# Cross-partition maxima of the layer-1 weight units through PSUM, with the work around the layer boundary reordered

A Trainium2 kernel in Tile, reviewed for correctness before it was run.

## The reference

~~~python
import jax, jax.numpy as jnp
from jax import lax
import numpy as np
D_MODEL = 1024
BATCH = 1
SEQ = 1024
DEPTH = 2
N_MIXERS = 2
N_A = (DEPTH + 1) // 2
N_B = DEPTH // 2
N_META = 16
EXPAND = 2
E_CONV = EXPAND * D_MODEL
CONV_WIDTH = 3
E_MLSTM = EXPAND * D_MODEL
N_HEADS = 4
DV = E_MLSTM // N_HEADS
DK = DV // 2
QK = N_HEADS * DK
CHUNK = 64
RMS_EPS = 1e-6
kernel_name = "hybrid_shortconv_mlstm_interleaved"
def _rmsnorm(x, w):
    xf = x.astype(jnp.float32)
    y = xf * lax.rsqrt(jnp.mean(xf * xf, axis=-1, keepdims=True) + RMS_EPS)
    return (y * w.astype(jnp.float32)).astype(x.dtype)
def _short_conv_mixer(u, w_in, w_conv, w_out):
    proj = u @ w_in
    b_gate, c_gate, xin, z = jnp.split(proj, 4, axis=-1)
    y = lax.conv_general_dilated(
        c_gate * xin, w_conv[:, None, :].astype(u.dtype),
        window_strides=(1,), padding=[(CONV_WIDTH - 1, 0)],
        dimension_numbers=("NWC", "WIO", "NWC"), feature_group_count=E_CONV)
    return (jax.nn.silu(z) * b_gate * y) @ w_out
def _mlstm_chunk(carry, inp):
    c_state, n_state, m_state = carry
    q, k, v, logi, logf = inp
    L = q.shape[-2]
    b = jnp.cumsum(logf, axis=-1)
    causal = jnp.tril(jnp.ones((L, L), dtype=bool))
    log_d = jnp.where(causal, b[..., :, None] - b[..., None, :] + logi[..., None, :], -jnp.inf)
    log_inter = b + m_state[..., None]
    m_row = jnp.maximum(log_inter, jnp.max(log_d, axis=-1))
    d = jnp.exp(log_d - m_row[..., None])
    inter = jnp.exp(log_inter - m_row)
    s = jnp.einsum("bhtd,bhsd->bhts", q, k) * d
    num = jnp.einsum("bhts,bhsv->bhtv", s, v) + inter[..., None] * jnp.einsum("bhtd,bhdv->bhtv", q, c_state)
    den = jnp.sum(s, axis=-1) + inter * jnp.einsum("bhtd,bhd->bht", q, n_state)
    h = num / jnp.maximum(jnp.abs(den), jnp.exp(-m_row))[..., None]
    log_w = b[..., -1:] - b + logi
    m_new = jnp.maximum(b[..., -1] + m_state, jnp.max(log_w, axis=-1))
    decay = jnp.exp(b[..., -1] + m_state - m_new)
    w = jnp.exp(log_w - m_new[..., None])
    c_new = decay[..., None, None] * c_state + jnp.einsum("bhs,bhsd,bhsv->bhdv", w, k, v)
    n_new = decay[..., None] * n_state + jnp.einsum("bhs,bhsd->bhd", w, k)
    return (c_new, n_new, m_new), h
def _mlstm_mixer(u, w_in, gate_b, head_norm_w, w_out):
    bsz, T, _ = u.shape
    proj = u @ w_in
    q, k, v, o, z, g = jnp.split(
        proj, [QK, 2 * QK, 2 * QK + E_MLSTM, 2 * QK + 2 * E_MLSTM, 2 * QK + 3 * E_MLSTM], axis=-1)
    g = g.astype(jnp.float32) + gate_b.astype(jnp.float32)
    logi = jnp.transpose(g[..., :N_HEADS], (0, 2, 1))
    logf = jnp.transpose(jax.nn.log_sigmoid(g[..., N_HEADS:]), (0, 2, 1))
    def heads(a, dh):
        return a.astype(jnp.float32).reshape(bsz, T, N_HEADS, dh).transpose(0, 2, 1, 3)
    q = heads(q, DK) * (DK ** -0.5)
    k = heads(k, DK)
    v = heads(v, DV)
    seqs = (q, k, v, logi, logf)
    def chunks(a):
        real = a[:, :, N_META:]
        nc = real.shape[2] // CHUNK
        return jnp.moveaxis(real.reshape(bsz, N_HEADS, nc, CHUNK, *real.shape[3:]), 2, 0)
    carry0 = (jnp.zeros((bsz, N_HEADS, DK, DV), jnp.float32),
              jnp.zeros((bsz, N_HEADS, DK), jnp.float32),
              jnp.zeros((bsz, N_HEADS), jnp.float32))
    carry, h_meta = _mlstm_chunk(carry0, tuple(a[:, :, :N_META] for a in seqs))
    _, h_real = lax.scan(_mlstm_chunk, carry, tuple(chunks(a) for a in seqs))
    h_real = jnp.moveaxis(h_real, 0, 2).reshape(bsz, N_HEADS, T - N_META, DV)
    h = jnp.concatenate([h_meta, h_real], axis=2).transpose(0, 2, 1, 3)
    h = h * lax.rsqrt(jnp.mean(h * h, axis=-1, keepdims=True) + RMS_EPS)
    h = h * head_norm_w.astype(jnp.float32).reshape(N_HEADS, DV)
    h = h.reshape(bsz, T, E_MLSTM).astype(u.dtype) * jax.nn.sigmoid(o) * jax.nn.silu(z)
    return h @ w_out
def setup_inputs(seed: int = 0) -> dict:
    key = jax.random.key(seed)
    ks = jax.random.split(key, 12)
    f32 = jnp.float32
    x = jax.random.normal(ks[0], (BATCH, SEQ, D_MODEL), f32)
    meta_tokens = jax.random.normal(ks[1], (N_META, D_MODEL), f32)
    norm_w = 1.0 + 0.05 * jax.random.normal(ks[2], (DEPTH, D_MODEL), f32)
    conv_in_w = jax.random.normal(ks[3], (N_A, D_MODEL, 4 * E_CONV), f32) * D_MODEL ** -0.5
    conv_w = jax.random.normal(ks[4], (N_A, CONV_WIDTH, E_CONV), f32) * CONV_WIDTH ** -0.5
    conv_out_w = jax.random.normal(ks[5], (N_A, E_CONV, D_MODEL), f32) * E_CONV ** -0.5
    n_in = 2 * QK + 3 * E_MLSTM + 2 * N_HEADS
    mlstm_in_w = jax.random.normal(ks[6], (N_B, D_MODEL, n_in), f32) * D_MODEL ** -0.5
    i_bias = 0.1 * jax.random.normal(ks[7], (N_B, N_HEADS), f32)
    f_bias = jnp.linspace(3.0, 6.0, N_HEADS, dtype=f32)[None, :] + 0.1 * jax.random.normal(ks[8], (N_B, N_HEADS), f32)
    mlstm_gate_b = jnp.concatenate([i_bias, f_bias], axis=-1)
    mlstm_head_norm_w = 1.0 + 0.05 * jax.random.normal(ks[9], (N_B, E_MLSTM), f32)
    mlstm_out_w = jax.random.normal(ks[10], (N_B, E_MLSTM, D_MODEL), f32) * E_MLSTM ** -0.5
    final_norm_w = 1.0 + 0.05 * jax.random.normal(ks[11], (D_MODEL,), f32)
    return {"x": x, "meta_tokens": meta_tokens, "norm_w": norm_w, "conv_in_w": conv_in_w,
            "conv_w": conv_w, "conv_out_w": conv_out_w, "mlstm_in_w": mlstm_in_w,
            "mlstm_gate_b": mlstm_gate_b, "mlstm_head_norm_w": mlstm_head_norm_w,
            "mlstm_out_w": mlstm_out_w, "final_norm_w": final_norm_w}
def reference(x, meta_tokens, norm_w, conv_in_w, conv_w, conv_out_w, mlstm_in_w,
              mlstm_gate_b, mlstm_head_norm_w, mlstm_out_w, final_norm_w):
    bsz = x.shape[0]
    meta = jnp.broadcast_to(meta_tokens.astype(x.dtype)[None], (bsz, N_META, D_MODEL))
    h = jnp.concatenate([meta, x], axis=1)
    for i in range(DEPTH):
        u = _rmsnorm(h, norm_w[i])
        j = i // N_MIXERS
        if i % N_MIXERS == 0:
            h = h + _short_conv_mixer(u, conv_in_w[j], conv_w[j], conv_out_w[j])
        else:
            h = h + _mlstm_mixer(u, mlstm_in_w[j], mlstm_gate_b[j], mlstm_head_norm_w[j], mlstm_out_w[j])
    h = _rmsnorm(h, final_norm_w)
    return h[:, N_META:]
_drawn_inputs = setup_inputs
def setup_inputs(seed=0):
    import zlib
    import numpy as np
    out = dict(_drawn_inputs(seed))
    spreads = {}
    factors = {'mlstm_head_norm_w': 4.128}
    for name, (base, spread) in spreads.items():
        noise = np.random.default_rng([zlib.crc32(name.encode()), seed]).standard_normal(out[name].shape)
        drawn = base * np.exp(spread * noise) if base else spread * noise
        out[name] = __import__('jax').numpy.asarray(drawn.astype(out[name].dtype))
    for name, factor in factors.items():
        out[name] = (out[name] * factor).astype(out[name].dtype)
    return out
~~~

## The kernel before

This version passed the check below.

Parts that the change does not touch are left out, as marked.

~~~python
from contextlib import ExitStack
from copy import copy
from functools import partial
import concourse.bass as bass
import concourse.tile as tile
from concourse import bass_isa, mybir
from concourse._compat import with_exitstack
F32 = mybir.dt.float32
F16 = mybir.dt.float16
I32 = mybir.dt.int32
AF = mybir.ActivationFunctionType
ALU = mybir.AluOpType
AX = mybir.AxisListType
PSUM = bass.MemoryType.PSUM
DRAM = bass.MemoryType.DRAM
P = 128
D = 1024
KT = D // P
NMETA = 16
SEQ = 1024
TOK = NMETA + SEQ
TH = TOK // 2
NJ = 16
NG = 4
NH = 4
DV = 512
NC = 4
CHUNK = SEQ // NC
EPS = 1e-6
HALF = 512
RISE = 18
SPLIT0 = ((slice(0, 264), slice(264, 528)), (slice(528, 784), slice(784, 1040)))
SPLIT1 = tuple(tuple(slice(NMETA + p * 512 + i * 256, NMETA + p * 512 + (i + 1) * 256) for i in range(2)) for p in range(2))
WT = 12
UT = 7
QKV_SCALE = 2.0 ** -16
TINY = 2.0 ** -100
OPS = ("P1", "P2", "P6", "P5", "P7", "P3", "P4")
PASSES = ((0, 0), (0, 1), (1, 0))
# ... lines 40 to 42 left out
def trunk(ctx, tc, hx, wci, wco, wqk, wv, woz, wg, wmo, cw, nw, gb, hnw, fnw, out):
    nc = tc.nc
    const = ctx.enter_context(tc.tile_pool(name="const", bufs=1))
    small = ctx.enter_context(tc.tile_pool(name="small", bufs=4))
    wraw = ctx.enter_context(tc.tile_pool(name="wraw", bufs=3))
    wsum = ctx.enter_context(tc.tile_pool(name="wsum", bufs=2))
    whl = ctx.enter_context(tc.tile_pool(name="whl", bufs=5))
    big = ctx.enter_context(tc.tile_pool(name="big", bufs=1))
    bounce = ctx.enter_context(tc.tile_pool(name="bounce", bufs=4, space=DRAM))
    spreading = {}
    class Largest:
        def __init__(self, mx, name, k=1, by_dram=False):
            if mx.shape[1] > k:
                m1 = small.tile([P, 2], F32, tag="m1", name=f"m0_{name}")[:, :k]
# ... lines 57 to 59 left out
            for i in range(k):
# ... lines 61 to 63 left out
                else:
                    row = bounce.tile([1, P], F32, tag="row", name=f"row_{name}_{i}")
                    nc.sync.dma_start(row.rearrange("o (p n) -> (o p) n", n=1), mx[:, i : i + 1])
                    t = spreading["pool"].tile([P, P], F32, tag="all", name=f"all_{name}_{i}")
                    nc.sync.dma_start(t, row.partition_broadcast(P))
                self.all.append(t)
        def get(self):
            m1 = small.tile([P, 2], F32, tag="m1", name=f"m1_{self.name}")[:, : len(self.all)]
# ... lines 72 to 74 left out
    def exponent(mx, name):
        m1 = (mx if isinstance(mx, Largest) else Largest(mx, name)).get()
        nc.vector.tensor_scalar(out=m1, in0=m1, scalar1=TINY, scalar2=None, op0=ALU.max)
        e = small.tile([P, 1], I32, tag="e", name=f"e_{name}")
        nc.vector.tensor_scalar(out=e, in0=m1.bitcast(I32), scalar1=0x7F800000, scalar2=None, op0=ALU.bitwise_and)
        return e
    def block_scale(mx, t, name):
        e = exponent(mx, name)
        s = small.tile([P, 1], F32, tag="s", name=f"s_{name}", bufs=8)
        inv = small.tile([P, 1], F32, tag="inv", name=f"inv_{name}", bufs=8)
        nc.vector.tensor_scalar(out=s.bitcast(I32), in0=e, scalar1=-1.0, scalar2=float((254 + t) << 23), op0=ALU.mult, op1=ALU.add)
        nc.vector.tensor_scalar(out=inv.bitcast(I32), in0=e, scalar1=float(t << 23), scalar2=None, op0=ALU.subtract)
        return s, inv
    def times(a, b, name, tag="ds"):
        t = small.tile([P, 1], F32, tag=tag, name=name, bufs=8)
# ... lines 90 to 102 left out
                (eng or nc.vector).tensor_tensor(out=lo, in0=raw, in1=hi, op=ALU.subtract)
            else:
                nc.vector.scalar_tensor_tensor(out=lo, in0=raw, scalar=s, in1=hi, op0=ALU.mult, op1=ALU.subtract)
    class Unit:
        def __init__(self, src, name, a21=False, layer=None, plain=False):
            self.src, self.name, self.a21, self.layer, self.plain, self.left = src, name, a21, layer, plain, 5
            self.ops, self.r, self.mx, self.rooms, self.sums, self.raws, self.seen = {}, None, None, {}, [], None, set()
        def put(self, raw, names, tag, only=("hi", "lo")):
            n = raw.shape[1]
            if tag not in self.rooms:
                self.rooms[tag] = tuple(whl.tile([P, 2, 512], F16, tag=x, name=f"{x}{tag}_{self.name}") for x in ("whi", "wlo"))
            t = self.rooms[tag]
            split(pair(t, slice(None), slice(0, n)), raw, self.s, only=only)
            for i, x in enumerate(names):
                self.ops[x] = pair(t, slice(None), i)
        def load(self, which=(0, 1)):
            self.r = self.r or [None, None]
            for i in which:
                r = self.raws[i] if self.raws else wraw.tile([P, 2, 512], F32, tag="raw", name=f"r{i}_{self.name}")
                nc.sync.dma_start(r, self.src[:, 2 * i : 2 * i + 2])
                self.r[i] = r
        def largest(self, which=(0, 1)):
            if self.mx is None:
                self.mx = small.tile([P, 2], F32, tag="mx", name=f"mx_{self.name}")
            for i in which:
                absmax(self.mx[:, i : i + 1], self.r[i].rearrange("p a b -> p (a b)"))
            self.found(which)
        def found(self, which):
            self.seen |= set(which)
            if len(self.seen) == self.mx.shape[1]:
                self.top = Largest(self.mx, self.name, by_dram=self.raws is not None)
        def largest_in(self, *quarters):
            if self.mx is None:
                self.mx = small.tile([P, 4], F32, tag="mx4", name=f"mx_{self.name}", bufs=1)
            for i in quarters:
                absmax(self.mx[:, i : i + 1], self.r[i // 2][:, i % 2, :])
            self.found(quarters)
        def scales(self):
            self.s, self.inv = block_scale(self.top, WT, self.name)
            if self.layer is not None:
                self.ds = times(self.inv, inv_u[self.layer], f"ds_{self.name}")
        def sum(self, i):
            (a11, a12), (a21, a22) = ([r[:, x, :] for x in range(2)] for r in self.r)
            if i % 2 == 0:
                self.sums.append(wsum.tile([P, 2, 512], F32, tag="sum", name=f"s{i}_{self.name}"))
            t = self.sums[i // 2]
            s1, s2 = self.sums[0][:, 1, :], self.sums[0][:, 0, :]
            o, a, b, op = ((s1, a21, a22, ALU.add), (s2, s1, a11, ALU.subtract), (t[:, 0, :], a11, a21, ALU.subtract), (t[:, 1, :], a12, s2, ALU.subtract))[i]
            nc.gpsimd.tensor_tensor(out=o, in0=a, in1=b, op=op)
        def operands(self, step, *only):
            only = only or ("hi", "lo")
            if step == "a":
                self.put(self.r[0], ("P1", "P2"), step, only)
            elif step == "b":
                self.put(self.sums[0], ("P6", "P5"), step, only)
            elif step == "c":
                self.put(self.sums[1], ("P7", "P3"), step, only)
            elif self.a21:
                self.put(self.r[1], ("A21", "P4"), step, only)
            else:
                self.put(self.r[1][:, 1:2, :], ("P4",), step, only)
        def stages(self):
            if self.plain:
                for stage in (self.load, self.largest, self.scales):
                    stage()
                    yield
# ... lines 169 to 173 left out
            if self.r is None:
                self.load()
            if self.mx is None:
                self.largest()
            self.scales()
            for i in range(4):
                self.sum(i)
            yield
            for step in "abcd":
                self.operands(step)
                yield
    class GateUnit:
        def __init__(self, src, name):
            self.src, self.name, self.left = src, name, 2
        def stages(self):
            raw = wraw.tile([P, 2, 512], F32, tag="raw", name=f"raw_{self.name}")[:, 0, :]
            nc.sync.dma_start(raw, self.src)
            mx = small.tile([P, 2], F32, tag="mx", name=f"mx_{self.name}")[:, 0:1]
            absmax(mx, raw)
            self.s, self.inv = block_scale(mx, WT, self.name)
            yield
            self.w = whl.tile([P, 2, 512], F16, tag="whi", name=f"whl_{self.name}").rearrange("p a (k c) -> p (a k) c", c=128)
            split((self.w[:, :, 0:64], self.w[:, :, 64:128]), raw.rearrange("p (k c) -> p k c", c=64), self.s)
            yield
    units = {}
    order = []
    def announce(key, unit, by_steps=True):
        units[key] = unit
# ... lines 202 to 221 left out
    class Operands:
        def __init__(self, groups, spare=None, s=None, t1=0):
            self.first = t1
            self.q = [list(q) + [None] for q, _ in groups]
            for q, t in zip(self.q, spare or [q[3] for q in self.q]):
# ... lines 227 to 229 left out
        def hi(self, x, i, gs=None):
            for g in gs or range(len(self.q)):
                o, q = self.dst[g][x][0], self.q[g][i]
                if self.s is None:
# ... lines 234 to 288 left out
    for j in range(NJ):
        announce(f"xc{j}", Unit(wci[2 * j], f"xc{j}", layer=0, plain=j == 0))
        announce(f"zb{j}", Unit(wci[2 * j + 1], f"zb{j}", layer=0))
        G = j // 4 - 1
# ... lines 293 to 311 left out
    h = big.tile([P, KT, TOK], F32, name="h")
    nw_sb = const.tile([P, 2, KT], F32, name="nw_sb")
# ... lines 314 to 316 left out
    ones = const.tile([P, P], F32, name="ones")
    nc.vector.memset(ones, 1.0)
    ident = const.tile([P, P], F32, name="ident")
    nc.vector.memset(ident, 1.0)
    nc.gpsimd.affine_select(out=ident, in_=ident, pattern=[[-1, P]], compare_op=ALU.is_equal, fill=0.0, base=0, channel_multiplier=1)
    with tc.tile_pool(name="rise", bufs=1, space=PSUM) as p:
        rise = p.tile([P, P], F32, name="rise")
        for _ in range(RISE):
            nc.tensor.matmul(rise, ones, ones, start=True, stop=True)
    ident16 = const.tile([P, P], F16, name="ident16")
    nc.gpsimd.tensor_copy(ident16, ident)
    eps = const.tile([P, 1], F32, name="eps")
    nc.vector.memset(eps, EPS)
    root = const.tile([P, 1], F32, name="root")
    nc.scalar.activation(root, eps, AF.Sqrt)
    kept_pool = ctx.enter_context(tc.tile_pool(name="keep", bufs=1, side="right", reuse_waits="tile"))
    l0 = ExitStack()
    spreading["pool"] = l0.enter_context(tc.tile_pool(name="largest", bufs=3, side="right", reuse_waits="tile"))
    nws, inv_u, s_u = [], [], []
    for i in range(2):
        mx = small.tile([P, 1], F32, tag="mx", name=f"mx_nw{i}")
        absmax(mx, nw_sb[:, i, :])
        s, inv = block_scale(mx, UT, f"nw{i}")
        sk = const.tile([P, 1], F32, name=f"s_u{i}")
        nc.vector.tensor_copy(sk, s)
        ik = const.tile([P, 1], F32, name=f"inv_u{i}")
        nc.vector.tensor_copy(ik, inv)
        w = const.tile([P, KT], F32, name=f"nws{i}")
# ... lines 345 to 348 left out
    class Rstd:
        def __init__(self, tmp, acc, n, blocks, name, sums=None):
            self.tmp, self.acc, self.n, self.blocks, self.name = tmp, acc, n, blocks, name
            self.sums = acc[:, 1024 - blocks :] if sums is None else sums[:, :blocks]
# ... lines 353 to 357 left out
        def root(self, blocks=None):
            b = blocks or slice(0, self.blocks)
            if self.r is None:
                self.r = self.tmp.tile([P, self.blocks], F32, name=f"r_{self.name}")
            r = self.r[: self.n, b]
            nc.scalar.activation(r, self.sums[: self.n, b], AF.Sqrt, scale=1.0 / D, bias=eps[: self.n])
            nc.vector.reciprocal(r, r)
        def spread(self, blocks=None):
            run = blocks or slice(0, self.blocks)
            n = self.n
# ... lines 368 to 378 left out
        def back(self, rs=None):
            at = self.spread()
            rs = self.tmp.tile([P, self.n * self.blocks], F32, name=f"rs_{self.name}") if rs is None else rs
            nc.scalar.copy(rs, at)
            return rs
    class Normed:
        def __init__(self, pool, i, cols, name, spare=None):
            self.i, self.cols = i, cols
            n = cols[0].stop - cols[0].start
            self.rooms = tiles = [pool.tile([P, 2, 2, 2, n], F32, name=f"u32_{name}_{r}") for r in range(2)]
            self.quarters = [[t[:, kh, :, nh, :] for kh in range(2) for nh in range(2)] for t in tiles]
            self.spare = spare or [pool.tile([P, 2, n], F32, name=f"spare_{name}_{r}") for r in range(2)]
# ... lines 391 to 404 left out
    class Squares:
        def __init__(self, pool, w, name):
            self.pool, self.w, self.name = pool, w, name
            self.room = pool.tile([P, 2, 2, w], F32, name=f"ssq_{name}")
            self.sums, self.terms = [None, None], [[], []]
            self.quarters, self.squares = [], []
        def square(self):
            nh, hv = self.quarters.pop(0)
            if self.sums[nh] is not None:
                sq = self.pool.tile([P, 2, self.w], F32, tag="sq", name=f"sq_{self.name}", bufs=3)
# ... lines 415 to 428 left out
    def pool(stack, name, **kw):
        return stack.enter_context(tc.tile_pool(name=name, reuse_waits="tile", **{"bufs": 1, **kw}))
    cw_sb = const.tile([P, NJ, 3], F32, name="cw_sb")
    nc.sync.dma_start(cw_sb, cw)
    gb_sb = const.tile([64, 1], F32, name="gb_sb")
    nc.sync.dma_start(gb_sb, gb)
    hnw_sb = const.tile([P, NJ], F32, name="hnw_sb")
    nc.sync.dma_start(hnw_sb, hnw)
    fnw_sb = const.tile([P, KT], F32, name="fnw_sb")
    nc.sync.dma_start(fnw_sb, fnw)
    ps0, ahead = ExitStack(), ExitStack()
    with l0:
# ... lines 441 to 444 left out
        QW = TH // 2
        def v2(t):
            return t.rearrange("p (c n) -> p c n", c=2)
        def acc_tile(name):
            return psum.tile([P, 2, 512], F32, tag="acc", name=name)
# ... lines 450 to 455 left out
        uo0 = [[tuple(p.tile([P, 2, TH], F16, name=f"u0_{r}_{x}_{i}") for x in ("hi", "lo")) for i in range(len(OPS))] for r, p in enumerate((kept_pool, ub_b))]
        cols = [slice(0, TH), slice(TH, TOK)]
        row = pool(t0, "row0")
        cx = row.tile([P, 2 + TOK], F32, name="cx")
        nc.vector.memset(cx[:, 0:2], 0.0)
        cxr = cx[:, 2:].rearrange("p (a n) -> p a n", a=2)
        def row_tile(tag, name):
            return row.tile([P, 2, TH], F32, tag=tag, name=name)
        def copy_out(acc, ds, tag, name):
            t = cpp.tile([P, 528], F32, tag="cp", name=f"{tag}_{name}")[:, :TH]
            nc.scalar.activation(v2(t), used(acc), AF.Identity, scale=ds)
            return t
        with ExitStack() as n0:
            nt = pool(n0, "nt0")
            b12 = tuple(nt.tile([P, 4, TH], F16, name=f"b12_{x}") for x in ("hi", "lo"))
# ... lines 471 to 573 left out
        gt = tuple(tmp.tile([P, 7, 2, TH], F16, name=f"g_{x}") for x in ("hi", "lo"))
# ... lines 575 to 728 left out
        def copy_two(acc, ds, name):
            n = acc.shape[2]
            t = cpp.tile([P, 528], F32, tag="cp", name=name)[:, : 2 * n].rearrange("p (a n) -> p a n", a=2)
# ... lines 732 to 738 left out
        def group_ops(G, g32, mxg):
            s, inv = block_scale(mxg, WT, f"g{G}")
            if G == 3:
                flat = g32.rearrange("p e a n -> p e (a n)")
                for cs, ops in zip(SPLIT0, part_ops):
                    moving_ops([([flat[:, 2 * kh : 2 * kh + 2, c] for kh in range(2) for c in cs], ops)], s, nc.gpsimd)
            else:
                moving_ops([([g32[:, 2 * kh : 2 * kh + 2, i, :] for kh in range(2) for i in range(2)], ops_in(gt))], s)
            return inv
        pending = None
        invs = {}
        def between():
            if pending is not None:
                invs[pending[0]] = group_ops(*pending)
        for j in range(NJ):
            jj = j % 4
            if jj == 0:
                g_new = tmp.tile([P, 4, 2, TH], F32, tag="g32", name=f"g32_{j}")
                m_new = small.tile([P, 4], F32, tag="mxg", name=f"mxg_{j}", bufs=2)
            if j == NJ - 1:
                early = pool(ahead, "ahead", side="right")
                for un in range(2):
                    unit = units[f"co3_{un}"]
                    unit.raws = [early.tile([P, 2, 512], F32, name=f"early_{un}_{i}") for i in range(2)]
# ... lines 763 to 765 left out
            if pending is not None:
                G = pending[0]
                pending = None
                if G < 2:
                    conv_out(G, invs[G])
            if jj == 3:
                pending = (j // 4, g_new, m_new)
        between()
        conv_out(2, invs[2])
        t0.close()
        del spreading["psum"]
        l1 = ExitStack()
        ctx.push(l1)
        ub = pool(l1, "ub1")
        uo = tuple(ub.tile([P, 7, 4, HALF], F16, name=f"u1_{x}") for x in ("hi", "lo"))
        um = ub.tile([P, KT, 48], F16, name="um")
        nc.gpsimd.memset(um, 0.0)
        u_ops = {x: pair(uo, slice(None), i) for i, x in enumerate(OPS)}
        meta = slice(0, NMETA)
        halves = [slice(NMETA, NMETA + HALF), slice(NMETA + HALF, TOK)]
        free = [t for ops in uo0[0] for t in ops]
        def kept_tile(dtype=F16, n=TOK):
# ... lines 788 to 792 left out
        spots = [kept_tile(F32, TOK // 2) for _ in range(3)]
        w_tiles = [t[:, :HALF] for t in spots]
        def kept_at(which, mh, nh):
            t, off = {"k": (kt_, NMETA), "q": (qt, 0)}[which]
            return tuple(x[mh][:, off + nh * HALF : off + (nh + 1) * HALF] for x in t)
        qkv = const.tile([P, 1], F32, name="qkv")
        nc.vector.memset(qkv, QKV_SCALE)
# ... lines 800 to 805 left out
        def plain(ops, mh, kt, sl=slice(0, P)):
            x = (("P1", "P2"), ("A21", "P4"))[mh][kt // 4]
            o = (kt % 4) * P
            return pair(ops[x], slice(None), slice(o + sl.start, o + sl.stop))
        def meta_products(ops, pm, opened=False):
            for mh in range(2):
                for kt in range(KT):
                    w = plain(ops, mh, kt)
                    first, last = mh == 0 and kt == 0, mh == 1 and kt == KT - 1
                    mm(pm[:, mh * 48 : (mh + 1) * 48], w[0], um[:, kt, :], first and not opened, False)
                    mm(pm[:, mh * 48 : mh * 48 + NMETA], w[1], um[:, kt, 0:NMETA], False, last)
        def meta_keys(pm, name):
            pm = pm.rearrange("p (m n) -> p m n", m=2)
            k32 = small.tile([P, 2, NMETA], F32, tag="k32", name=name, bufs=2)
# ... lines 820 to 823 left out
        dram = l1.enter_context(tc.tile_pool(name="dram1", bufs=1, space=DRAM))
        e_d = dram.tile([NH, TOK], F32, name="e_d")
        m_d = dram.tile([NH, TOK], F32, name="m_d")
        i_d = dram.tile([NH, TOK], F32, name="i_d")
# ... lines 828 to 836 left out
        def room(x):
            t = uo[0][:, OPS.index(x)]
            return t[:, 0:2], t[:, 2:4]
        units["co3_1"].rooms = {"a": room("P7"), "b": room("P4"), "c": room("P3"), "d": room("P6")}
        ds3 = {}
        for un in range(2):
# ... lines 843 to 845 left out
            else:
                unit.scales()
                for i in range(4):
                    unit.sum(i)
                unit.operands("a")
                unit.operands("d")
            ds = times(unit.inv, invs[3], f"ds_co3_{un}")
            for part in range(2):
                ds3[un, part] = ds
        ahead.close()
        g_unit = take("g")
        dsg = times(g_unit.inv, inv_u[1], "dsg")
        nt = pool(l0, "nt1", side="right")
        sqs = [Squares(nt, 264 - 8 * part, f"b{part}") for part in range(2)]
        u32 = Normed(nt, 1, halves, "b", [x.room.rearrange("p a b n -> p (a b n)")[:, : 2 * HALF].rearrange("p (a n) -> p a n", a=2) for x in sqs])
        u = Operands(
            [(q, {x: pair(uo, slice(None), i, slice(2 * r, 2 * r + 2)) for i, x in enumerate(OPS)}) for r, q in enumerate(u32.quarters)],
            u32.spare,
        )
        m32 = nt.tile([P, KT, NMETA], F32, name="m32")
        k_unit, q_unit, v_unit = units.pop("k0"), units.pop("q0"), units["v0_0"]
        k_unit.load()
        q_unit.load((0,))
        pool_, vector = nc.gpsimd, nc.vector
        rstds, rs, at = [None, None], [None, None], [None, None]
        def square(part):
            sqs[part].square()
        def add(part, eng):
            sqs[part].add(eng)
        def totals(part, nh, then=None, behind=0):
            if rstds[part] is None:
                rstds[part] = Rstd(nt, flat(acc_tile(f"psm{part}")), (88, 128)[part], (6, 4)[part], f"b{part}")
            fillers.extend([lambda: None] * behind)
            for nh in (nh,) if then is None else (nh, then):
                fillers.extend(sqs[part].total(rstds[part], nh))
        def rooted(part):
            while fillers:
                fill()
            rstds[part].root()
        def spread(part):
            at[part] = rstds[part].spread()
        def copied(part):
            rs[part] = nt.tile([P, at[part].shape[1]], F32, name=f"rs_b{part}")
# ... lines 889 to 891 left out
        def scale(x, part, gs, eng=None):
            u32.scale(x, tokens(rs[part] if eng else at[part], part), gs, eng)
        def meta_columns():
            nc.gpsimd.tensor_tensor(out=m32, in0=h[:, :, meta], in1=rs[0][:, None, meta].broadcast_to([P, KT, NMETA]), op=ALU.mult)
            nc.gpsimd.tensor_tensor(out=m32, in0=m32, in1=nws[1][:, :, None].broadcast_to([P, KT, NMETA]), op=ALU.mult)
            split((um[:, :, 0:NMETA], um[:, :, 32 : 32 + NMETA]), m32, None)
        def table(func=AF.Sqrt):
            nc.scalar.activation(root, eps, func)
        k_sum, q_sum = k_unit.sum, q_unit.sum
        first, second, both = (0,), (1,), (0, 1)
        co3 = units["co3_1"].operands
        plan = {
            (0, 0, "P2"): [(square, 0), (k_unit.largest, (0,))],
            (0, 0, "P6"): [(table,)],
            (0, 0, "P5"): [(k_unit.largest, (1,))],
            (0, 0, "P7"): [(co3, "b", "hi")],
            (0, 0, "P3"): [(square, 0), (square, 0)],
            (0, 0, "P4"): [(k_unit.scales,), (square, 0), (co3, "b", "lo")],
            (1, 0, "P1"): [(add, 0, pool_), (co3, "c", "hi")],
            (1, 0, "P2"): [(square, 0), (co3, "c", "lo")],
            (1, 0, "P5"): [(add, 0, pool_)],
            (1, 0, "P7"): [(add, 0, vector)],
            (1, 0, "P3"): [(square, 0), (square, 0)],
            (1, 0, "P4"): [(square, 0), (add, 0, vector), (add, 0, vector), (totals, 0, 1, 0, 20)],
            (0, 1, "P1"): [(u32.gain, 2, first), (k_sum, 0), (k_sum, 1)],
            (0, 1, "P2"): [(k_unit.operands, "a"), (q_unit.load, (1,)), (square, 1), (u32.gain, 2, second), (q_unit.largest, (0,)), (k_sum, 2)],
            (0, 1, "P6"): [(rooted, 0), (k_sum, 3)],
            (0, 1, "P5"): [(spread, 0), (copied, 0), (scale, 0, 0, first), (scale, 2, 0, first, pool_)],
            (0, 1, "P7"): [(u.hi, "P1", 0, first), (scale, 0, 0, second), (scale, 2, 0, second, pool_), (q_unit.largest, (1,))],
            (0, 1, "P3"): [(square, 1), (square, 1), (u.hi, "P1", 0, second), (u.lo, "P1", 0, first)],
            (0, 1, "P4"): [(square, 1), (u.lo, "P1", 0, second), (meta_columns,), (q_unit.scales,)],
            (1, 1, "P1"): [(u.hi, "P2", 2, first), (add, 1, pool_)],
            (1, 1, "P2"): [(square, 1), (u.hi, "P2", 2, second), (add, 1, pool_)],
            (1, 1, "P6"): [(u.lo, "P2", 2, first, pool_), (k_unit.operands, "b")],
            (1, 1, "P5"): [(add, 1, vector)],
            (1, 1, "P7"): [(q_unit.operands, "a", "hi"), (u.lo, "P2", 2, second, pool_)],
            (1, 1, "P3"): [(totals, 1, 0, None, 4), (square, 1), (square, 1), (add, 1, vector)],
            (1, 1, "P4"): [(square, 1), (q_unit.operands, "a", "lo"), (totals, 1, 1, 0)],
        }
        def hook(un, part, name, quarters):
# ... lines 932 to 934 left out
        with by_hand(mybir.EngineType.PE):
            add_product(
                "co3", [[part_lane(o, c)] for o, c in zip(part_ops, SPLIT0)], ds3, copy_two, hook,
                lambda un, part, tag: un == part == 1 and tag == "u3", [(un, part) for part in range(2) for un in range(2)],
            )
            acc = {x: acc_tile(f"{x}0") for x in "qk"}
            pg = acc_tile("pg")
            def gate_terms(o, terms, first, last):
                w = g_unit.w
                for i, (kt, hi, lo) in enumerate(terms):
                    mm(o, w[:, kt, :], hi, first and i == 0, False)
                    fill()
                    mm(o[:64], w[:, kt, 0:64], lo, False, last and i == len(terms) - 1)
                    fill()
            def gates_of(c, x, k0, first=False, last=False):
                gate_terms(pg[:, c], [(k0 + k, *pair(u_ops[x], slice(None), k)) for k in range(4)], first, last)
            unit_of = {"k": k_unit, "q": q_unit}
            def run(which, x, i, fresh=False):
                ops = unit_of[which].ops[x]
# ... lines 954 to 959 left out
            def axpy(which, i, t):
                nc.vector.scalar_tensor_tensor(out=t, in0=acc[which][:, i], scalar=qkv, in1=t, op0=ALU.mult, op1=ALU.add)
            more = rs[0][:, :HALF]
            of = {("k", 0, 0): w_tiles[0], ("q", 0, 0): w_tiles[1], ("k", 1, 1): w_tiles[2], ("q", 1, 1): more, ("k", 0, 1): w_tiles[0], ("q", 0, 1): w_tiles[1]}
            def kept(which, mh, nh):
# ... lines 965 to 969 left out
            rooms = [[cpp.tile([P, 528], F32, tag="cp", name=f"c_{x}{i}").bitcast(F16)[:, :1024].rearrange("p (a n) -> p a n", a=2) for i in range(2)] for x in "kq"]
# ... lines 971 to 980 left out
            q_sum(3)
            q_unit.operands("b")
            spread(1)
            copied(1)
            scale(1, 1, both)
            scale(3, 1, both, pool_)
            run("k", "P1", 0, True)
            q_unit.operands("c")
            copy_acc("k", 0, of["k", 0, 0])
            run("q", "P1", 0, True)
            u.t1(gs=first)
            u.t1(gs=second)
            copy_acc("q", 0, of["q", 0, 0])
            u.hi("P5", 0)
            run("k", "P2", 1, True)
            axpy("k", 1, of["k", 0, 0])
            u.t3(pool_)
            u.t2()
            run("q", "P2", 1, True)
# ... lines 1000 to 1002 left out
            kept("k", 0, 0)
            u.hi("P6", 4)
            u.lo("P3", 3)
            kept("q", 0, 0)
            pgm = rstds[1].acc[:, 512 : 512 + NMETA]
            gate_terms(pgm, [(k, um[:, k, 0:NMETA], um[:, k, 32 : 32 + NMETA]) for k in range(KT)], True, True)
            gates_of(1, "P1", 0, first=True)
            run("k", "P5", 1, True)
            copy_acc("k", 1, of["k", 1, 1])
# ... lines 1012 to 1014 left out
            copy_acc("q", 1, of["q", 1, 1])
            u.lo("P6", 4)
            u.t4(pool_)
            u.hi("P7", 1)
            u.lo("P7", 1)
            sq_rooms = [nt.tile([P, 2, 264], F32, tag="sq", name=f"d_{i}", bufs=3).rearrange("p a n -> p (a n)").bitcast(F16) for i in range(3)]
            k_unit.rooms["d"] = [t[:, :1024].rearrange("p (a n) -> p a n", a=2) for t in sq_rooms[:2]]
            q_unit.rooms["d"] = [sq_rooms[2][:, i * 512 : (i + 1) * 512].rearrange("p (a n) -> p a n", a=1) for i in range(2)]
            k_unit.operands("d")
            q_unit.operands("d")
            v_unit.load()
            run("k", "P3", 1)
            v_unit.largest()
            rows = [t.rearrange("p a b c n -> p (a b c n)") for t in u32.rooms]
            left = [t[:, 3 * TOK :] for t in rows]
            rows = [t[:, i * TOK : (i + 1) * TOK] for t in rows for i in range(3)]
            gate, real = sqs[0].room.rearrange("p a b n -> p (a b n)")[: 32 + NH, :TOK], slice(NMETA, TOK)
            m, e_row, logf, b, i_row = (rows[i][:NH] for i in (0, 1, 3, 4, 5))
            ga = rows[3][32 : 32 + NH]
            zero, ne = rs[1][:NH, : CHUNK + NMETA], left[0][:NH, :NC]
            for cols, src in ((real, pg.rearrange("p c n -> p (c n)")), (meta, pgm)):
                nc.scalar.activation(gate[:, cols], src[: 32 + NH], AF.Identity, scale=dsg[: 32 + NH], bias=gb_sb[: 32 + NH])
                nc.vector.scalar_tensor_tensor(out=gate[:, cols], in0=src[64 : 96 + NH], scalar=dsg[: 32 + NH], in1=gate[:, cols], op0=ALU.mult, op1=ALU.add)
            logi, gf = gate[:NH], gate[32 : 32 + NH]
            u.hi("P4", 2)
            u.lo("P4", 2, eng=pool_)
            nc.scalar.activation(ga, gf, AF.Abs)
            run("q", "P3", 1)
            km = rstds[1].acc[:, 512 + 128 : 512 + 128 + 96]
            meta_products(k_unit.ops, km, True)
            nc.scalar.activation(ga, ga, AF.Exp, scale=-1.0)
            table(AF.Ln)
            nc.vector.memset(zero, 0.0)
            v_unit.scales()
            v_unit.sum(0)
            v_unit.sum(1)
            run("k", "P6", 0)
            copy_acc("k", 0, of["k", 0, 1])
            nc.scalar.activation(ga, ga, AF.Ln, bias=1.0)
            table(AF.Exp)
            axpy("k", 1, of["k", 0, 1])
            nc.vector.scalar_tensor_tensor(out=logf, in0=gf, scalar=0.0, in1=ga, op0=ALU.min, op1=ALU.subtract)
            nc.vector.tensor_tensor_scan(out=m, data0=logf, data1=logi, initial=0.0, op0=ALU.add, op1=ALU.max)
            nc.sync.dma_start(m_d, m)
            run("q", "P6", 0)
            copy_acc("q", 0, of["q", 0, 1])
            axpy("q", 1, of["q", 0, 1])
# ... lines 1062 to 1064 left out
            kept("k", 0, 1)
            v_unit.operands("a", "hi")
            run("k", "P7", 0)
            axpy("k", 0, of["k", 1, 1])
# ... lines 1069 to 1078 left out
            run("q", "P7", 0)
            for c, s in enumerate(seg[: NC - 1]):
                nc.scalar.activation(w_row[:, s], a_row[:, s], AF.Exp, bias=ne[:, c : c + 1])
            axpy("q", 0, of["q", 1, 1])
            v_unit.operands("a", "lo")
            run("k", "P4", 0)
            keep_acc(kept_at("k", 1, 0), acc["k"][:, 0])
            kept("q", 0, 1)
            kept("k", 1, 1)
            for c in range(1, NC - 1):
                nc.sync.dma_start(decay[:, :, c - 1], i_d[:, seg[c].stop - 1].partition_broadcast(P))
            run("q", "P4", 0)
            nc.scalar.activation(qd[1][:, 1], acc["q"][:, 0, CHUNK:], AF.Copy, scale=QKV_SCALE)
# ... lines 1092 to 1101 left out
            for c in range(1, NC):
                nc.gpsimd.tensor_tensor(out=qd[c], in0=qd[c], in1=dec[:, c - 1 : c].broadcast_to([P, 2, CHUNK]), op=ALU.mult)
            meta_keys(km, "k32_0")
            v_unit.sum(2)
            v_unit.sum(3)
            for step_ in "bcd":
                v_unit.operands(step_)
        ps0.close()
        psum = pool(l1, "ps1", bufs=4, space=PSUM)
    one = pool(l1, "one1")
    def acc_tile(name):
        return psum.tile([P, 512], F32, tag="acc", name=name)
    def s_tile(name):
        return psum.tile([P, 512], F32, tag="s", name=name)
    spreading["psum"] = s_tile
    tmp = pool(l1, "tmp1")
    def w_tile(name):
        return tmp.tile([P, HALF], F32, tag="w", name=name, bufs=4)
    def project(name, sc, on11, on12, on21, on22, fresh_tile=w_tile, tokens_out=False, extra=None, during=None):
# ... lines 1121 to 1125 left out
        def run(x, acc, fresh):
            if not tokens_out:
                feed([(acc, slice(None))], lambda kt: pair(ops[x], slice(None), slice(kt * P, (kt + 1) * P)), lambda kt, c: pair(u_ops[x], slice(None), kt, c), 4, fresh)
                return
# ... lines 1130 to 1169 left out
    n32 = [tmp.tile([P, 4, HALF], F32, name=f"n32_{i}") for i in range(2)]
    NR = 64 + NMETA
    v_m, kw_m, p_m = (spots[0].bitcast(F16)[:NR, i : i + n] for i, n in ((0, DV), (DV, 256), (DV + 256, CHUNK)))
    one_m = one.tile([NR, 1], F16, name="one_m")
# ... lines 1174 to 1177 left out
    ones16 = one.tile([P, 1], F16, name="ones16")
    nc.vector.memset(ones16, 1.0)
    def q_or_k(hd, which, ip=None):
        if which == 0:
            dec = decays(hd, ip.tile([P, SEQ - CHUNK], F32, name=f"dec{hd}"))
# ... lines 1183 to 1208 left out
    def score_units(hd, s_q, s_k):
        mx = small.tile([P, 2, 2], F32, tag="mxqk", name=f"mxqk{hd}", bufs=1)
# ... lines 1211 to 1215 left out
        e = small.tile([P, 2], I32, tag="eqk", name=f"eqk{hd}", bufs=1)
        nc.vector.tensor_scalar(out=e, in0=mq.bitcast(I32), scalar1=0x7F800000, scalar2=None, op0=ALU.bitwise_and)
        c = small.tile([P, 3], F32, tag="cqs", name=f"cqs{hd}", bufs=2)
# ... lines 1219 to 1222 left out
        kq = small.tile([P, 1], F32, tag="kq", name=f"kq{hd}", bufs=2)
# ... lines 1224 to 1237 left out
    def values(hd, at, during):
        v = tuple(at.tile([P, 8, DV], F16, name=f"v{x}_{hd}") for x in ("hi", "lo"))
        kv = small.tile([P, 2], F32, tag="kv", name=f"kv{hd}", bufs=2)
# ... lines 1241 to 1273 left out
        km = small.tile([P, 1], F32, tag="km", name=f"km{hd}", bufs=2)
        nc.vector.tensor_tensor(out=km, in0=kv[:, 0:1], in1=kv[:, 1:2], op=ALU.min)
        fix = small.tile([P, 2], F32, tag="fix", name=f"fix{hd}", bufs=2)
# ... lines 1277 to 1279 left out
    class Attention:
        def __init__(self, hd, at, ac, units):
# ... lines 1282 to 1286 left out
            self.nsum = at.tile([P, 2], F32, name=f"nsum{hd}")
# ... lines 1288 to 1307 left out
        def decayed_queries(self, c):
            t = tuple(self.at.tile([P, 2, CHUNK], F16, tag=f"qd{x}", name=f"qd{x}{self.hd}_{c}", bufs=2) for x in ("hi", "lo"))
            split(t, qd[c], self.c_q)
            self.qdc[c] = t
        def weights(self, c):
# ... lines 1313 to 1326 left out
            p32 = spots[2][:, : CHUNK + P] if c == 0 else self.ac.tile([P, CHUNK + P], F32, name=f"p32_{hd}_{c}")
# ... lines 1328 to 1332 left out
            p = tuple(at.tile([P, CHUNK + P], F16, tag=f"p{x}", name=f"p{x}{hd}_{c}", bufs=3) for x in ("hi", "lo"))
# ... lines 1334 to 1345 left out
        def state(self, v, c):
# ... lines 1347 to 1364 left out
            t = tuple(at.tile([P, 2, DV], F16, tag=f"st{x}", name=f"st{x}{hd}_{c}", bufs=2) for x in ("hi", "lo"))
# ... lines 1366 to 1379 left out
            nk = at.tile([P, 2], F32, tag="nk", name=f"nk{hd}_{c}", bufs=2)
# ... lines 1381 to 1403 left out
        def numerators(self, c, fix):
            half, o = c // 2, c % 2 * CHUNK
            for i in range(2):
                nc.vector.tensor_scalar(out=n32[half][:, 2 * i : 2 * i + 2, o : o + CHUNK], in0=self.num[c][i], scalar1=fix[:, i : i + 1], scalar2=None, op0=ALU.mult)
        def run(self, v, km, fix):
            self.state(v, 0)
            self.own(v, 0)
# ... lines 1411 to 1426 left out
            self.numerators(3, fix)
        def norms(self, half, km):
            hd, n = self.hd, n32[half]
            pd = s_tile(f"pd{hd}_{half}")
# ... lines 1431 to 1499 left out
    def last_products(gates, zp, gp):
# ... lines 1501 to 1522 left out
        gt1 = gp.tile([P, 2, 7, 2, n], F16, name="mg_last")
# ... lines 1524 to 1536 left out
        adds = {0: [], 1: []}
        def square(part, quarter, by_ones=False):
            nh, hv = quarter
            fresh = (part, nh) not in sums
# ... lines 1541 to 1572 left out
        with by_hand(mybir.EngineType.PE):
# ... lines 1574 to 1699 left out
            rs = [fq.tile([P, n], F32, name=f"rs_f0_{nh}") for nh in range(2)]
# ... lines 1701 to 1712 left out
    for hd in range(NH):
        with ExitStack() as st:
# ... lines 1715 to 1725 left out
            mxh = small.tile([P, 8], F32, tag="mxh", name=f"mxh{hd}", bufs=2)
            gates = Gates(hd, lambda name: zp.tile([P, HALF], F32, tag="z", name=name), mxh)
# ... lines 1728 to 1735 left out
        with ExitStack() as st:
            gp = pool(st, f"gp{hd}")
            gt = tuple(gp.tile([P, 7, 2, HALF], F16, name=f"mg{x}_{hd}") for x in ("hi", "lo"))
# ... lines 1739 to 1777 left out
_INS = ["hx", "wci", "wco", "wqk", "wv", "woz", "wg", "wmo", "cw", "nw", "gb", "hnw", "fnw"]
def kernel(**inputs):
# ... lines 1780 to 1785 left out
    for name in _INS:
        a = np.ascontiguousarray(laid[name])
        arrays[f"in_{name}_dram"] = a
        args.append(nc.dram_tensor(f"in_{name}_dram", a.shape, mybir.dt.from_np(a.dtype), kind="ExternalInput").ap())
    out = nc.dram_tensor("out_dram", (P, KT, SEQ), F32, kind="ExternalOutput").ap()
# ... lines 1791 to 1796 left out
~~~

## The change

The block scales of the `k0`, `q0` and `v0_0` weight units need a maximum over all partitions, and until now that maximum went through a DRAM bounce. The change spreads it with the PE into PSUM, as earlier units already do, at explicit points in the hand-ordered PE stream. `by_call` and `Unit.spread` separate finding the per-partition maximum from spreading it, and `GateUnit` likewise consumes its spread one stage later. Squares, meta columns, the "d" operands, the gate `Abs` and the meta key products move so that no engine waits on the new chain.

~~~diff
--- before.py
+++ after.py
@@ -105,9 +105,9 @@
                 nc.vector.scalar_tensor_tensor(out=lo, in0=raw, scalar=s, in1=hi, op0=ALU.mult, op1=ALU.subtract)
     class Unit:
         def __init__(self, src, name, a21=False, layer=None, plain=False):
             self.src, self.name, self.a21, self.layer, self.plain, self.left = src, name, a21, layer, plain, 5
-            self.ops, self.r, self.mx, self.rooms, self.sums, self.raws, self.seen = {}, None, None, {}, [], None, set()
+            self.ops, self.r, self.mx, self.rooms, self.sums, self.raws, self.seen, self.by_call = {}, None, None, {}, [], None, set(), False
         def put(self, raw, names, tag, only=("hi", "lo")):
             n = raw.shape[1]
             if tag not in self.rooms:
                 self.rooms[tag] = tuple(whl.tile([P, 2, 512], F16, tag=x, name=f"{x}{tag}_{self.name}") for x in ("whi", "wlo"))
@@ -128,10 +128,12 @@
                 absmax(self.mx[:, i : i + 1], self.r[i].rearrange("p a b -> p (a b)"))
             self.found(which)
         def found(self, which):
             self.seen |= set(which)
-            if len(self.seen) == self.mx.shape[1]:
+            if len(self.seen) == self.mx.shape[1] and not self.by_call:
                 self.top = Largest(self.mx, self.name, by_dram=self.raws is not None)
+        def spread(self):
+            self.top = Largest(self.mx, self.name)
         def largest_in(self, *quarters):
             if self.mx is None:
                 self.mx = small.tile([P, 4], F32, tag="mx4", name=f"mx_{self.name}", bufs=1)
             for i in quarters:
@@ -189,10 +191,11 @@
             raw = wraw.tile([P, 2, 512], F32, tag="raw", name=f"raw_{self.name}")[:, 0, :]
             nc.sync.dma_start(raw, self.src)
             mx = small.tile([P, 2], F32, tag="mx", name=f"mx_{self.name}")[:, 0:1]
             absmax(mx, raw)
-            self.s, self.inv = block_scale(mx, WT, self.name)
+            top = Largest(mx, self.name)
             yield
+            self.s, self.inv = block_scale(top, WT, self.name)
             self.w = whl.tile([P, 2, 512], F16, tag="whi", name=f"whl_{self.name}").rearrange("p a (k c) -> p (a k) c", c=128)
             split((self.w[:, :, 0:64], self.w[:, :, 64:128]), raw.rearrange("p (k c) -> p k c", c=64), self.s)
             yield
     units = {}
@@ -772,9 +775,8 @@
                 pending = (j // 4, g_new, m_new)
         between()
         conv_out(2, invs[2])
         t0.close()
-        del spreading["psum"]
         l1 = ExitStack()
         ctx.push(l1)
         ub = pool(l1, "ub1")
         uo = tuple(ub.tile([P, 7, 4, HALF], F16, name=f"u1_{x}") for x in ("hi", "lo"))
@@ -863,8 +865,10 @@
             u32.spare,
         )
         m32 = nt.tile([P, KT, NMETA], F32, name="m32")
         k_unit, q_unit, v_unit = units.pop("k0"), units.pop("q0"), units["v0_0"]
+        for unit in (k_unit, q_unit, v_unit):
+            unit.by_call = True
         k_unit.load()
         q_unit.load((0,))
         pool_, vector = nc.gpsimd, nc.vector
         rstds, rs, at = [None, None], [None, None], [None, None]
@@ -904,9 +908,9 @@
             (0, 0, "P2"): [(square, 0), (k_unit.largest, (0,))],
             (0, 0, "P6"): [(table,)],
             (0, 0, "P5"): [(k_unit.largest, (1,))],
             (0, 0, "P7"): [(co3, "b", "hi")],
-            (0, 0, "P3"): [(square, 0), (square, 0)],
+            (0, 0, "P3"): [(k_unit.spread,), (square, 0), (square, 0)],
             (0, 0, "P4"): [(k_unit.scales,), (square, 0), (co3, "b", "lo")],
             (1, 0, "P1"): [(add, 0, pool_), (co3, "c", "hi")],
             (1, 0, "P2"): [(square, 0), (co3, "c", "lo")],
             (1, 0, "P5"): [(add, 0, pool_)],
@@ -918,12 +922,12 @@
             (0, 1, "P6"): [(rooted, 0), (k_sum, 3)],
             (0, 1, "P5"): [(spread, 0), (copied, 0), (scale, 0, 0, first), (scale, 2, 0, first, pool_)],
             (0, 1, "P7"): [(u.hi, "P1", 0, first), (scale, 0, 0, second), (scale, 2, 0, second, pool_), (q_unit.largest, (1,))],
             (0, 1, "P3"): [(square, 1), (square, 1), (u.hi, "P1", 0, second), (u.lo, "P1", 0, first)],
-            (0, 1, "P4"): [(square, 1), (u.lo, "P1", 0, second), (meta_columns,), (q_unit.scales,)],
-            (1, 1, "P1"): [(u.hi, "P2", 2, first), (add, 1, pool_)],
-            (1, 1, "P2"): [(square, 1), (u.hi, "P2", 2, second), (add, 1, pool_)],
-            (1, 1, "P6"): [(u.lo, "P2", 2, first, pool_), (k_unit.operands, "b")],
+            (0, 1, "P4"): [(u.lo, "P1", 0, second)],
+            (1, 1, "P1"): [(square, 1), (u.hi, "P2", 2, first), (add, 1, pool_)],
+            (1, 1, "P2"): [(q_unit.spread,), (square, 1), (u.hi, "P2", 2, second), (add, 1, pool_)],
+            (1, 1, "P6"): [(q_unit.scales,), (u.lo, "P2", 2, first, pool_), (meta_columns,), (k_unit.operands, "b")],
             (1, 1, "P5"): [(add, 1, vector)],
             (1, 1, "P7"): [(q_unit.operands, "a", "hi"), (u.lo, "P2", 2, second, pool_)],
             (1, 1, "P3"): [(totals, 1, 0, None, 4), (square, 1), (square, 1), (add, 1, vector)],
             (1, 1, "P4"): [(square, 1), (q_unit.operands, "a", "lo"), (totals, 1, 1, 0)],
@@ -1019,13 +1023,10 @@
             u.lo("P7", 1)
             sq_rooms = [nt.tile([P, 2, 264], F32, tag="sq", name=f"d_{i}", bufs=3).rearrange("p a n -> p (a n)").bitcast(F16) for i in range(3)]
             k_unit.rooms["d"] = [t[:, :1024].rearrange("p (a n) -> p a n", a=2) for t in sq_rooms[:2]]
             q_unit.rooms["d"] = [sq_rooms[2][:, i * 512 : (i + 1) * 512].rearrange("p (a n) -> p a n", a=1) for i in range(2)]
-            k_unit.operands("d")
-            q_unit.operands("d")
             v_unit.load()
             run("k", "P3", 1)
-            v_unit.largest()
             rows = [t.rearrange("p a b c n -> p (a b c n)") for t in u32.rooms]
             left = [t[:, 3 * TOK :] for t in rows]
             rows = [t[:, i * TOK : (i + 1) * TOK] for t in rows for i in range(3)]
             gate, real = sqs[0].room.rearrange("p a b n -> p (a b n)")[: 32 + NH, :TOK], slice(NMETA, TOK)
@@ -1035,14 +1036,18 @@
             for cols, src in ((real, pg.rearrange("p c n -> p (c n)")), (meta, pgm)):
                 nc.scalar.activation(gate[:, cols], src[: 32 + NH], AF.Identity, scale=dsg[: 32 + NH], bias=gb_sb[: 32 + NH])
                 nc.vector.scalar_tensor_tensor(out=gate[:, cols], in0=src[64 : 96 + NH], scalar=dsg[: 32 + NH], in1=gate[:, cols], op0=ALU.mult, op1=ALU.add)
             logi, gf = gate[:NH], gate[32 : 32 + NH]
+            nc.scalar.activation(ga, gf, AF.Abs)
+            v_unit.largest()
             u.hi("P4", 2)
             u.lo("P4", 2, eng=pool_)
-            nc.scalar.activation(ga, gf, AF.Abs)
+            k_unit.operands("d")
+            q_unit.operands("d")
             run("q", "P3", 1)
-            km = rstds[1].acc[:, 512 + 128 : 512 + 128 + 96]
-            meta_products(k_unit.ops, km, True)
+            spreading["psum"] = lambda name: rstds[1].acc[:, :HALF]
+            v_unit.spread()
+            del spreading["psum"]
             nc.scalar.activation(ga, ga, AF.Exp, scale=-1.0)
             table(AF.Ln)
             nc.vector.memset(zero, 0.0)
             v_unit.scales()
@@ -1081,8 +1086,10 @@
                 nc.scalar.activation(w_row[:, s], a_row[:, s], AF.Exp, bias=ne[:, c : c + 1])
             axpy("q", 0, of["q", 1, 1])
             v_unit.operands("a", "lo")
             run("k", "P4", 0)
+            km = rstds[1].acc[:, 512 + 128 : 512 + 128 + 96]
+            meta_products(k_unit.ops, km, True)
             keep_acc(kept_at("k", 1, 0), acc["k"][:, 0])
             kept("q", 0, 1)
             kept("k", 1, 1)
             for c in range(1, NC - 1):
~~~

## The check

The check is the build for the chip, then a run in the instruction-level simulator with its race detector on. The run must end, and the outputs must be finite and agree with the reference within bounds. The ways it can end:

A. it passes
B. a data race: two accesses to the same memory (SBUF, PSUM or DRAM) that nothing orders, a PSUM bank conflict among them
C. a semaphore race: a wait that different increments can meet, or an increment or clear that is not ordered with a wait and can change what the wait sees
D. deadlock or hang: instructions wait on each other for ever, whether the build finds the cycle, the simulator stops, or the run times out
E. NaN or inf turns up in an output or on the way
F. wrong values: finite, but they differ from the reference by more than the check allows
G. a read of memory that was never written or still holds another tile's data, or an access out of bounds
H. the build refuses the kernel: no space, an operand or instruction that the hardware rules do not allow, or a check of the builder such as low-precision accumulation
I. the chip stops the program with an error

## The review, before the run

**PSUM slots for the k and q spreads (highest risk).** `acc_tile` is `[P, 2, 512]` F32, two banks. `psm1`, `k0`, `q0` and `pg` must be live together, so the pool has four slots and fills all eight banks.
- `k_unit.spread` at (0,0,P3) precedes `psm0`, whose first use is `totals` at (1,0,P4).
- `q_unit.spread` at (1,1,P2) follows the last read of `at[0]` at (0,1,P7) and precedes `psm1` at (1,1,P3).
- Each spread tile is one extra beside the product's own accumulators, as `psm0` and `psm1` already were.
- Its release needs only the reduction in `scales`, at (0,0,P4) and (1,1,P6). That does not depend on later PE work, so PE order closes no cycle.

**v spread into `rstds[1].acc[:, :HALF]`.** This is bank 0 of `psm1`. Its earlier content is the part-1 broadcast, last read by `copied(1)` and `scale(1, 1, both)`, well before. The accesses go through the same tile, so write-after-read is tracked. `Largest` has k=1, so one column is spread and nothing is overwritten by a second. The `[P, 512]` shape matches `s_tile`, which the same class already accepts.

**Written bits for `km`.** `meta_products(..., True)` never sets start and relies on `pgm`'s start having cleared bank 1. The Trainium skill's PSUM page says a start clears the output's 2 KiB bank in the written quadrants. The v spread touches bank 0 only. `pgm` sets columns 512–527, and `km` is 640–735. The bits under `km` are still clear after the move.

**Raw weight slots (least trust).** `wraw` has three slots, and `v_unit.load()` now precedes `k_unit.operands("d")` in code.
- k r1, q r0 and q r1 hold the slots. v r0 takes the slot of q r0, but v r1 waits for the "d" operands of k or q.
- `v_unit.largest()` also precedes those operands in code.
- The operands need k r1, q r1, scales and the `sq` rooms, none of which depends on v. The scheduler can run them while the second absmax is not ready.
- PE reaches `v_unit.spread` after `run("q", "P3", 1)`, which needs nothing from v. There is no cycle.

**Split weight slots.** `whl` has five per tag. Room "a" of k is now held until after `run("k", "P4", 0)`.
- `g`, ka, kb, qa and qb fill `whi`; kc and qc have rooms in `cpp`.
- The old code also held ka past `run("q", "P3", 1)`, because its meta products followed that run.
- In `whi`, va takes the slot of qa, free after `run("q", "P2", 1)`. No PE instruction in this block consumes va.
- v "b", "c" and "d" come after all k and q products.

**Moved `Abs` into `ga`.** `rows[3]` is columns 0–1039 of `u32.rooms[1]`. The P4 source is quarter 2, in columns 2048 onward. They are disjoint, and readers of quarters 0 and 1 come earlier in code.

**Squares.** Part 1 still has eight `square` calls and four `add` calls in the same relative order. The fourth square stays before the first add, so the `terms` lists are unchanged.

**Other checks.**
- `q_unit.scales` at (1,1,P6) precedes `operands("a", "hi")` at P7.
- `meta_columns` still precedes the `pgm` product and the reuse of `rs[0]` as `more`.
- "d" operands precede both P4 runs and `meta_products`; `meta_keys(km, ...)` still follows the latter.
- `GateUnit` keeps two yields, and `inv` is set before `dsg`.
- The late `del spreading["psum"]` happens before `s_tile` is installed. `psum` belongs to `ps0`, not to the closed `t0`.
- Numerics do not change, since the same maximum is found by a path other units already use.

Chances: A 82%, B 2%, C 1%, D 7%, E 1%, F 3%, G 2%, H 2%, I 0%.

Forecast: A

## The result

The version deadlocked.

~~~text
DeadlockException: Deadlock detected!
Tile r1_v0_0_10351 (needed by I-10352, InstDMACopy from kernel.py::122) is waiting for a slot of tag 'raw' of pool 'wraw' (bufs=3); all of that tag's slots are held by r0_v0_0_10349, r1_k0_9575, r1_q0_9863.
If the tiles on a line above must be live at the same time, raise bufs= for their tag or give some of them another tag.
  line 1798, in kernel: with tile.TileContext(nc, schedule_with_timeline_sim=True) as tc:
~~~

## The repair

A later version passed the same check. Against the failing version:

~~~diff
--- before.py
+++ after.py
@@ -1031,24 +1031,24 @@
             rows = [t[:, i * TOK : (i + 1) * TOK] for t in rows for i in range(3)]
             gate, real = sqs[0].room.rearrange("p a b n -> p (a b n)")[: 32 + NH, :TOK], slice(NMETA, TOK)
             m, e_row, logf, b, i_row = (rows[i][:NH] for i in (0, 1, 3, 4, 5))
             ga = rows[3][32 : 32 + NH]
             zero, ne = rs[1][:NH, : CHUNK + NMETA], left[0][:NH, :NC]
             for cols, src in ((real, pg.rearrange("p c n -> p (c n)")), (meta, pgm)):
                 nc.scalar.activation(gate[:, cols], src[: 32 + NH], AF.Identity, scale=dsg[: 32 + NH], bias=gb_sb[: 32 + NH])
                 nc.vector.scalar_tensor_tensor(out=gate[:, cols], in0=src[64 : 96 + NH], scalar=dsg[: 32 + NH], in1=gate[:, cols], op0=ALU.mult, op1=ALU.add)
             logi, gf = gate[:NH], gate[32 : 32 + NH]
-            nc.scalar.activation(ga, gf, AF.Abs)
-            v_unit.largest()
             u.hi("P4", 2)
             u.lo("P4", 2, eng=pool_)
+            nc.scalar.activation(ga, gf, AF.Abs)
             k_unit.operands("d")
             q_unit.operands("d")
+            v_unit.largest()
             run("q", "P3", 1)
             spreading["psum"] = lambda name: rstds[1].acc[:, :HALF]
             v_unit.spread()
             del spreading["psum"]
             nc.scalar.activation(ga, ga, AF.Exp, scale=-1.0)
             table(AF.Ln)
             nc.vector.memset(zero, 0.0)
             v_unit.scales()
             v_unit.sum(0)
~~~

## Why

**The fault.** The change moves `k_unit.operands("d")` and `q_unit.operands("d")` behind both `v_unit.load()` and `v_unit.largest()`. The pool `wraw` has `bufs=3`, and four tiles of tag `raw` are then wanted at once.

**How the slots fill.**
- `k_unit.load()` and `q_unit.load((0,))` take the three slots.
- The entry `(0, 1, "P2")` lists `q_unit.load((1,))`. The last printed reader of k's first half is `k_sum` 3 in the entry `(0, 1, "P6")`, and after it q's second half can take that slot.
- `v_unit.load()` then brings two more tiles. Its first takes the slot of q's first half.
- This leaves `r0_v0_0`, `r1_k0` and `r1_q0`, which are the three holders in the message. `r1_v0_0` has no slot. Its DMA is the `nc.sync.dma_start` of `load`, at kernel.py::122.

**Code order in the failing version.** The waiting DMA in `v_unit.load()` comes first. Next is `v_unit.largest()`, whose second `absmax` reads `r1_v0_0`. After it come `k_unit.operands("d")` and `q_unit.operands("d")`, the last printed readers of `r1_k0` and `r1_q0`.

**Who waits for whom.** The second `absmax` waits for the DMA, and the DMA waits for a slot.
- `r0_v0_0` cannot free one. Its later readers, `sum` and `operands("a")`, need scales or come after `v_unit.scales()`, and those scales need the maximum over both halves.
- `r1_k0` and `r1_q0` are freed by the "d" operands, which stand behind the `absmax`.

If one engine keeps the `absmax` ahead of part of the "d" split, the cycle closes. A printed line of `split` computes `lo` from `raw` with `nc.vector.scalar_tensor_tensor`, so VectorE is the likely engine.

**The repair.** On the printed code, the move that bears on the wait is that of `v_unit.largest()`, now behind both "d" calls. The last printed readers of `r1_k0` and `r1_q0` then precede the first reader of `r1_v0_0`. A slot comes free, the DMA runs and the `absmax` follows.

This removes the cycle and does not merely quiet the check, since `bufs` is still 3 and the build completes. `v_unit.load()` still stands before the "d" calls in the passing version. A DMA that waits for its slot there is therefore harmless by itself.

The repair also moves `nc.scalar.activation(ga, gf, AF.Abs)` behind the P4 operands. That line touches no `raw` tile, so on the printed code it has no part in the wait. No run separates the two moves. `by_call`, `Unit.spread`, the spread into `rstds[1].acc[:, :HALF]`, the `GateUnit` split and the moved `meta_products` are unchanged in the passing version, so they are not enough to cause the deadlock.

**What is not settled.** Tile may reorder ready work, and nothing printed says why the "d" operands did not run ahead of the stalled `absmax`. The bodies of `absmax` and `by_hand` and most of `split` are left out. The message names the slot and its holders but not the instruction that blocks their release. Moving `v_unit.largest()` alone should be enough, but that is not run.

## On a chip

The build refuses this version, so nothing of it reaches a chip. If the same order were emitted with the `absmax` ahead of the "d" split on VectorE, it would hang there too, because the Trainium skill's page on TensorE calls the VectorE queue strict FIFO. That the two share this engine in this order is inferred from the code and not shown.

## The review in hindsight

The review found the right place. Under "Raw weight slots (least trust)" it counted three slots, said that "v r1 waits for the "d" operands of k or q", and added that "`v_unit.largest()` also precedes those operands in code."

The step that went wrong is: "Only PE is ordered by hand. ... The scheduler can run them while the second absmax is not ready." That Tile may reorder ready work was taken to mean that it would do so here, although `by_hand` orders Pool, DVE, Activation and SP too, not only PE. Data dependences were checked, but whether one engine runs both the `absmax` and part of the split, and in which order, was not.

The printed code gave a warning. In the old version both "d" calls stood before `v_unit.load()`, so code order alone freed the slots. After the change, code order needs `r0_v0_0`, `r1_v0_0`, `r1_k0` and `r1_q0` live at the second `absmax`, four tiles in three slots. The `nc.vector` line in `split` puts at least one form of the `lo` step on VectorE. A schedule safe only if the scheduler hoists later work past a stalled instruction deserved far more than 7% for D.

## What to carry to other kernels

When a change moves the last readers of a tile, recount the slots of its tag in code order: at each read, list the tile being read and every tile whose load stands before that tile's load and whose last reader is still to come. If the list exceeds `bufs`, do not rely on the scheduler to hoist the freeing readers past the stalled one. A load that stands early, as in the passing version, is not by itself the fault, but check that nothing the freeing readers need waits behind it. The first reader of the new tile should follow the last readers of the tiles whose slot it needs.
